# A change to a kernel

A Trainium2 kernel in Tile for eight cores. Each change is traced through the code before it is run; then its result is given, and at the end why.

## The inputs

From the reference program:

~~~python
D_MODEL = 1024
BATCH = 1
SEQ = 512
DEPTH = 1
PLE_DIM = 256
N_HEADS = 8
HEAD_DIM = 64
N_KV_HEADS = 2
HEADS_PER_GROUP = N_HEADS // N_KV_HEADS
L_CMP = 32
D_STRIDE = 16
CMP_HIDDEN = 256
L_SLC = 64
N_SEL = 16
WINDOW = 512
Q_BLOCK = 128
N_BUCKETS = 32
MAX_EXACT = N_BUCKETS // 2
MAX_DISTANCE = 128
D_CONV = D_MODEL // 2
CONV_WIDTH = 31
D_FF = 2816
FFN_CONV_WIDTH = 3
EPS = 1e-6
NEG = -1e30
FORCE = 1e4
N_CONV_IN = 2 * D_CONV
N_Q = N_HEADS * HEAD_DIM
N_KV = 6 * N_KV_HEADS * HEAD_DIM
N_NSA_GATE = 3 * N_HEADS
N_MERGE = 2 * D_MODEL
N_IN = N_CONV_IN + N_Q + N_KV + N_NSA_GATE + N_MERGE
kernel_name = "hybrid_conformer_nsa_gated_block"
_first_inputs = setup_float32
_narrow_inputs = setup_float32
~~~

The reference program's inputs, by name, type and shape, before any split over the cores:

~~~text
x: bfloat16 [1, 512, 1024]
p: bfloat16 [1, 1, 512, 256]
rel_bias: bfloat16 [32, 8]
norm_mix: bfloat16 [1, 1024]
w_in: bfloat16 [1, 1024, 4376]
conv_dw_w: bfloat16 [1, 31, 512]
conv_dw_b: bfloat16 [1, 512]
conv_ln_g: bfloat16 [1, 512]
conv_ln_b: bfloat16 [1, 512]
w_conv_out: bfloat16 [1, 512, 1024]
cmp_pe_k: bfloat16 [1, 32, 64]
cmp_pe_v: bfloat16 [1, 32, 64]
w_ck1: bfloat16 [1, 2048, 256]
w_ck2: bfloat16 [1, 256, 64]
w_cv1: bfloat16 [1, 2048, 256]
w_cv2: bfloat16 [1, 256, 64]
w_attn_out: bfloat16 [1, 512, 1024]
w_out: bfloat16 [1, 1024, 1024]
norm_ffn: bfloat16 [1, 1024]
w_up: bfloat16 [1, 1024, 5632]
ffn_dw_w: bfloat16 [1, 3, 5632]
ffn_dw_b: bfloat16 [1, 5632]
w_down: bfloat16 [1, 2816, 1024]
norm_ple: bfloat16 [1, 1024]
w_ple_gate: bfloat16 [1, 1024, 1024]
w_ple: bfloat16 [1, 256, 1024]
norm_final: bfloat16 [1024]
~~~

## The kernel

This version passes the check below.

~~~python
import numpy as np
import ml_dtypes
from concourse import mybir
import concourse.bass as bass
BF = mybir.dt.bfloat16
F32 = mybir.dt.float32
FR = mybir.dt.float32r
ALU = mybir.AluOpType
ACTF = mybir.ActivationFunctionType
AX = mybir.AxisListType
GROUPS = [list(range(8))]
W8 = ("core_a", "core_b", "hbm")
W4 = ("core_b", "hbm")
EPS = 1e-6
def input_shard_spec():
    return {
        "p": (None, None, W8, None),
        "rel_bias": (None, W8),
        "conv_dw_w": (None, None, W8),
        "conv_dw_b": (None, W8),
        "conv_ln_g": (None, W8),
        "conv_ln_b": (None, W8),
        "w_ck1": (None, None, W4),
        "w_cv1": (None, None, W4),
        "w_ck2": (None, W4, None),
        "w_cv2": (None, W4, None),
        "w_down": (None, W8, None),
    }
def _bias_onehot():
    u = np.arange(1040)
    dist = 511 - u
    n = np.maximum(dist, 0)
    nf = np.maximum(n, 16).astype(np.float32)
    large = 16 + (np.log(nf / np.float32(16)) / np.float32(np.log(8.0)) * np.float32(16)).astype(np.int32)
    large = np.minimum(large, 31)
    b = np.where(n < 16, n, large)
    oh = np.zeros((33, 1040), np.float32)
    oh[b, u] = 1.0
    oh[:, dist < 0] = 0.0
    oh[32, dist < 0] = 1.0
    return oh
def kernel(tc, ins, outs):
    nc = tc.nc
    out = outs[0]
    x = ins["x"]
    bf = ml_dtypes.bfloat16
    pp_ = np.arange(128)
    c_mat = nc.inline_tensor(np.hstack([
        np.eye(128), np.vstack([np.eye(64), np.eye(64)]),
        (pp_[:, None] % 64 == pp_[None, :] % 64) / 1024.0, np.eye(128)[::-1]]).astype(bf))
    c_hot = nc.inline_tensor(_bias_onehot().astype(bf))
    gm = np.zeros((8, 2), np.float32)
    gm[:4, 0] = 0.5
    gm[4:, 1] = 0.5
    c_gm = nc.inline_tensor(gm)
    MULT, ADD, SUB, MAX, POW = ALU.mult, ALU.add, ALU.subtract, ALU.max, ALU.pow
    V, A, P, T, S = nc.vector, nc.scalar, nc.gpsimd, nc.tensor, nc.sync
    def stt(out, in0, s, in1, op0, op1, eng=None, **kw):
        return (eng or V).scalar_tensor_tensor(out=out, in0=in0, scalar=s, in1=in1, op0=op0, op1=op1, **kw)
    def ts(out, in0, s1, s2=None, op0=MULT, op1=None, eng=None):
        if s2 is None:
            return (eng or V).tensor_scalar(out=out, in0=in0, scalar1=s1, scalar2=None, op0=op0)
        else:
            return (eng or V).tensor_scalar(out=out, in0=in0, scalar1=s1, scalar2=s2, op0=op0, op1=op1)
    def tt(out, in0, in1, op, eng=None):
        return (eng or V).tensor_tensor(out=out, in0=in0, in1=in1, op=op)
    with tc.sbuf_pool(name="sb", bufs=1) as pool, \
            tc.tile_pool(name="ps", bufs=1, space=bass.MemoryType.PSUM) as psp, \
            tc.tile_pool(name="dr", bufs=1, space=bass.MemoryType.DRAM) as drp:
        def sb(shape, dt, name, tag=None):
            return pool.tile(shape, dt, name=name, tag=tag or name)
        def pg(shape, dt, name):
            return psp.tile(shape, dt, name=name, tag="g", bufs=7)
        wps = psp.tile([128, 512], F32, name="wps", tag="w", bufs=1)
        def warm(lhs, rhs, n):
            for _ in range(n):
                T.matmul(wps[0:lhs.shape[1], 0:rhs.shape[1]], lhs, rhs, start=True, stop=True)
        def gate(dma, inst):
            tc.add_manual_dep(dma.ins, inst.ins.name, mybir.DependencyInfo(mybir.DependencyClass.Sync, mybir.DependencyReason.DATA), reason="pace bulk loads")
        def exchange(pairs, pattern, stream=None):
            with tc.collective(replica_groups=GROUPS, shared_outs=[d for d, _ in pairs], sems=1, stream=stream) as cc:
                (recv,) = cc.sems
                n = 0
                for d, s in pairs:
                    kw = {"repeat": pattern} if "S" not in pattern.split("->")[0] else {"rearrange": pattern}
                    n += cc.remote_dma_broadcast_einops(d, s, remote_sem=recv, **kw)
                cc.wait_inc(recv, n, acquire=[d for d, _ in pairs])
        mats = sb([128, 448], BF, "mats")
        eye = mats[:, 0:128]
        eye2 = mats[:, 128:192]
        rev = mats[:, 320:448]
        xr = sb([128, 4, 1024], BF, "xr")
        st1 = sb([8, 128], BF, "st1")
        st2 = sb([34, 64], BF, "st2")
        brow = sb([1, 64], BF, "brow")
        st3 = sb([32, 2, 64], BF, "st3")
        st4 = sb([8, 384], BF, "st4")
        hot = sb([33, 1040], BF, "hot")
        relc = sb([33, 1], BF, "relc")
        gmt = sb([128, 2], F32, "gmt")
        order = tc.manual_schedule()
        order.__enter__()
        wz = sb([128, 512], BF, "wz")
        V.memset(wz[:], 0.0)
        V.memset(relc[:], -1e30)
        A.dma_start(out=mats[:], in_=c_mat[:, :])
        A.dma_start(out=st1[:], in_=ins["norm_mix"][0].rearrange("(k p) -> k p", p=128))
        nc.scalar.preload_act_table_set("exp_and_others")
        for i in range(2):
            S.dma_start(out=xr[:, i, :], in_=x[0, 128 * i:128 * i + 128, :])
        S.dma_start(out=relc[0:32, :], in_=ins["rel_bias"][:, :])
        S.dma_start(out=hot[:], in_=c_hot[:, :])
        for i in range(2, 4):
            S.dma_start(out=xr[:, i, :], in_=x[0, 128 * i:128 * i + 128, :])
        warm(wz[:, 0:128], wz[:], 7)
        pid = nc.partition_id()
        gid = pid // 4
        o64 = gid * 64
        wi = ins["w_in"][0].rearrange("(k p) c -> p k c", p=128)
        zp_cm = tc.sbuf_pool(name="zp", bufs=1)
        zp = zp_cm.__enter__()
        def zt(shape, dt, name, tag=None):
            return zp.tile(shape, dt, name=name, tag=tag or name)
        r_kk = zt([128, 8, 2, 64], BF, "r_kk")
        r_q = zt([128, 8, 68], BF, "r_q")
        r_v = zt([128, 8, 2, 64], BF, "r_v")
        r_a = zt([128, 8, 2, 64], BF, "r_a")
        r_u = zt([128, 8, 2, 64], BF, "r_u")
        r_m = zt([128, 8, 256], BF, "r_m")
        r_c1 = zt([128, 32, 64], BF, "r_c1")
        r_c2 = zt([64, 2, 64], BF, "r_c2")
        w_kk = zt([128, 8, 2, 64], FR, "w_kk")
        w_q = zt([128, 8, 68], FR, "w_q")
        w_v = zt([128, 8, 2, 64], FR, "w_v")
        w_a = zt([128, 8, 2, 64], FR, "w_a")
        w_u = zt([128, 8, 2, 64], FR, "w_u")
        w_m = zt([128, 8, 256], FR, "w_m")
        wc1 = zt([128, 32, 64], FR, "wc1")
        wc2 = zt([64, 2, 64], FR, "wc2")
        xT = zt([128, 8, 512], FR, "xT")
        blk = zt([128, 32, 32], FR, "blk")
        for j in range(2):
            S.dma_start(out=r_kk[:, :, j, :], in_=wi[:, :, bass.ds(o64 + (1792 + 256 * j), 64)])
        S.dma_start(out=r_q[:, :, 0:64], in_=wi[:, :, bass.ds(pid * 64 + 1024, 64)])
        S.dma_start(out=r_q[:, :, 64:68], in_=wi[:, :, bass.ds(pid * 3 + 2304, 4)])
        for j in range(2):
            S.dma_start(out=r_a[:, :, j, :], in_=wi[:, :, bass.ds(o64 + (1536 + 128 * j), 64)])
        for j in range(2):
            S.dma_start(out=r_v[:, :, j, :], in_=wi[:, :, bass.ds(o64 + (1920 + 256 * j), 64)])
        P.dma_start(out=st2[0:31, :], in_=ins["conv_dw_w"][0])
        P.dma_start(out=st2[31:32, :], in_=ins["conv_dw_b"][:, :])
        P.dma_start(out=st2[32:33, :], in_=ins["conv_ln_g"][:, :])
        P.dma_start(out=st2[33:34, :], in_=ins["conv_ln_b"][:, :])
        P.dma_start(out=brow[:], in_=ins["conv_dw_b"][:, :])
        P.dma_start(out=st3[:, 0, :], in_=ins["cmp_pe_k"][0])
        P.dma_start(out=st3[:, 1, :], in_=ins["cmp_pe_v"][0])
        xo = sb([128, 512], BF, "xo")
        pr = sb([64, 256], BF, "pr")
        wco = sb([128, 4, 1024], BF, "wco")
        wao = sb([128, 4, 1024], BF, "wao")
        wout = sb([128, 8, 1024], BF, "wout")
        wpl = sb([128, 2, 1024], BF, "wpl")
        gf = sb([128, 512], BF, "gf")
        gp = sb([128, 512], BF, "gp")
        gl = sb([128, 512], BF, "gl")
        ones = sb([128, 128], FR, "ones")
        onesf = sb([128, 128], F32, "onesf")
        onesb = sb([1, 128], BF, "onesb")
        mhalf = sb([128, 4], F32, "mhalf")
        A2 = sb([128, 544], BF, "A2")
        rowv = sb([1, 1040], BF, "rowv")
        scr = drp.tile([1, 1040], BF, name="scr")
        tb = sb([128, 912], BF, "tb")
        gcol = sb([128, 8], F32, "gcol")
        ss = sb([128, 4], F32, "ss")
        junk = sb([128, 1024], BF, "junk", tag="shA")
        junk2 = sb([128, 1024], BF, "junk2", tag="shB")
        rst = sb([128, 4], F32, "rst")
        dg = sb([128, 4, 128], FR, "dg")
        eye4 = sb([4, 4], FR, "eye4")
        RB = sb([128, 512], F32, "RB")
        pe = sb([128, 32], F32, "pe")
        cw = sb([128, 34], F32, "cw")
        wv = sb([128, 16], BF, "wv")
        lng = sb([128, 2], F32, "lng")
        D = sb([128, 16, 64], BF, "D")
        kk = sb([128, 512], FR, "kk")
        qq = sb([128, 512], FR, "qq")
        za = sb([128, 512], FR, "za")
        vT = sb([128, 512], BF, "vT")
        vv = sb([128, 4, 128], BF, "vv")
        gT = sb([4, 512], FR, "gT")
        gt = sb([128, 4, 4], F32, "gt")
        hx = sb([64, 2, 32], F32, "hx")
        h2 = sb([64, 2, 32], F32, "h2")
        hg = sb([64, 2, 32], FR, "hg")
        ck = sb([64, 96], FR, "ck")
        cka = sb([64, 8, 96], FR, "cka")
        stl = sb([128, 8], F32, "stl")
        sta = sb([128, 8, 8], F32, "sta")
        gid_e = sb([64, 2, 64], FR, "gid_e")
        kc = sb([64, 32], FR, "kc")
        vc = sb([32, 64], BF, "vc")
        cm = sb([128, 4], F32, "cm")
        csum = sb([128, 4], F32, "csum")
        Pc = sb([128, 4, 32], BF, "Pc")
        rc = sb([128, 4], F32, "rc")
        cmask = sb([128, 1], F32, "cmask")
        PcT = sb([32, 4, 128], BF, "PcT")
        mgt = sb([128, 8, 2, 64], BF, "mgt")
        mga = sb([128, 8, 2, 64], BF, "mga")
        sred = sb([128, 8], F32, "sred")
        lv = sb([128, 4], F32, "lv")
        nmu = sb([128, 4], F32, "nmu")
        cn = sb([128, 4, 64], BF, "cn")
        a3 = sb([64, 512], BF, "a3")
        a3a = sb([128, 4, 64], BF, "a3a")
        oa = sb([128, 4, 64], BF, "oa")
        PR = [sb([128, 2, 512], BF, "PR%d" % i) for i in range(4)]
        PTs = [sb([128, 2, 512], BF, "PTs%d" % i) for i in range(2)]
        oT = sb([64, 512], BF, "oT")
        nm = sb([128, 4, 2], F32, "nm")
        sm = sb([128, 4, 2], F32, "sm")
        rs = sb([128, 4, 2], F32, "rs")
        dgs = sb([128, 4, 3, 128], BF, "dgs")
        foldr = sb([128, 128], FR, "foldr")
        V.memset(onesf[:], 1.0)
        V.memset(onesb[:], 1.0)
        V.memset(mhalf[:], -0.5)
        V.memset(wv[:], 0.0)
        V.memset(blk[:, :, 31:32].bitcast(F32), 0.0)
        V.memset(ck[:].bitcast(F32), 0.0)
        V.memset(st4[:, 352:384], 0.0)
        V.memset(cmask[:], 1.0)
        V.memset(A2[:], 0.0)
        V.tensor_copy(ones[:], onesf[:])
        V.tensor_copy(foldr[:], mats[:, 192:320])
        V.tensor_copy(eye4[:], eye[0:4, 0:4])
        P.affine_select(out=cmask[:], in_=cmask[:], compare_op=ALU.is_ge, fill=0.0, base=-31, pattern=[[0, 1]], channel_multiplier=1)
        def sq(i, eng):
            if eng is A:
                A.activation(junk[:], xr[:, i, :], ACTF.Square, accum_out=ss[:, i:i + 1])
            else:
                stt(junk2[:], xr[:, i, :], 1.0, xr[:, i, :], MULT, MULT, accum_out=ss[:, i:i + 1])
        sq(0, A)
        pt = pg([128, 8], BF, "ptg")
        T.transpose(pt[:], st1[:], eye[0:8, 0:8])
        V.tensor_copy(gcol[:], pt[:])
        def xt(h, k2):
            pt = pg([128, 2, 256], BF, "ptx")
            for j in range(2):
                for i in range(2):
                    T.transpose(pt[:, j, 128 * i:128 * i + 128], xr[:, 2 * h + i, 128 * (2 * k2 + j):128 * (2 * k2 + j) + 128], eye)
            for j in range(2):
                k = 2 * k2 + j
                if j == 0:
                    ts(xT[:, k, 256 * h:256 * h + 256], pt[:, j], gcol[:, k:k + 1])
                else:
                    A.activation(xT[:, k, 256 * h:256 * h + 256], pt[:, j], ACTF.Copy, scale=gcol[:, k:k + 1])
        for k2 in range(4):
            xt(0, k2)
        pbs = []
        for o, n in ((0, 512), (512, 512), (1024, 16)):
            ps = pg([1, 512], F32, "pbias")
            T.matmul(ps[:, 0:n], relc[:], hot[:, o:o + n], start=True, stop=True)
            pbs.append((ps, o, n))
        for b_, (ps, o, n) in enumerate(pbs):
            (A.copy if b_ != 1 else V.tensor_copy)(rowv[:, o:o + n], ps[:, 0:n])
        P.tensor_copy(w_kk[:, 0:4], r_kk[:, 0:4])
        P.dma_start(out=scr[:, :], in_=rowv[:])
        for k2 in range(4):
            xt(1, k2)
        V.tensor_copy(w_kk[:, 4:8], r_kk[:, 4:8])
        sq(1, V)
        sq(2, A)
        sq(3, A)
        P.tensor_copy(w_q[:], r_q[:])
        P.tensor_copy(w_a[:], r_a[:])
        ts(rst[:], ss[:], 1.0 / 1024, EPS, MULT, ADD)
        tt(rst[:], rst[:], mhalf[:], POW, eng=P)
        sf = scr[:, :]
        P.dma_start(out=tb[:], in_=bass.AP(sf.tensor, sf.offset, [[1, 128], [1, 912]]))
        for j in range(2):
            S.dma_start(out=r_u[:, :, j, :], in_=wi[:, :, bass.ds(pid * 64 + 512 * j, 64)])
        S.dma_start(out=r_c1[0:64, :, :], in_=ins["w_ck1"][0].rearrange("(l d) h -> d l h", d=64))
        S.dma_start(out=r_c1[64:128, :, :], in_=ins["w_cv1"][0].rearrange("(l d) h -> d l h", d=64))
        S.dma_start(out=r_c2[:, 0, :], in_=ins["w_ck2"][0])
        S.dma_start(out=r_c2[:, 1, :], in_=ins["w_cv2"][0])
        S.dma_start(out=gmt[:], in_=c_gm[bass.ds(pid, 1), :].broadcast_to([128, 2]))
        S.dma_start(out=r_m[:], in_=wi[:, :, bass.ds(pid * 256 + 2328, 256)])
        P.tensor_copy(w_v[:], r_v[:])
        def zmm(wk, name, m=128):
            ps = pg([128, 512], F32, name)
            for k in range(8):
                T.matmul(ps[0:m, :], wk(k), xT[:, k, :], start=k == 0, stop=k == 7)
            return ps
        def fl(w):
            return lambda k: w[:, k].rearrange("p j c -> p (j c)")
        zkk = zmm(fl(w_kk), "zkk")
        pt = pg([64, 34], BF, "ptc")
        T.transpose(pt[:], st2[:], eye[0:34, 0:34])
        V.tensor_copy(cw[0:64, :], pt[:])
        V.tensor_copy(cw[64:128, :], pt[:])
        ts(wv[0:64, :], cw[0:64, 0:31:2], 0.5)
        ts(wv[64:128, 1:16], cw[64:128, 1:31:2], 0.5)
        ts(lng[:], cw[:, 32:34], 0.5)
        pt = pg([128, 32], BF, "ptp")
        T.transpose(pt[:], st3[:].rearrange("l j d -> l (j d)"), eye[0:32, 0:32])
        V.tensor_copy(pe[:], pt[:])
        zq = zmm(lambda k: w_q[:, k], "zq", 68)
        for i in range(4):
            ts(dg[:, i, :], eye, rst[:, i:i + 1])
        zza = pg([128, 512], F32, "zza")
        prb = pg([128, 512], F32, "prb")
        for k in range(8):
            if k == 3:
                for i in range(4):
                    g_w = T.matmul(prb[:, 128 * i:128 * i + 128], ones[:], dg[:, i, :], start=True, stop=True)
            T.matmul(zza[:], fl(w_a)(k), xT[:, k, :], start=k == 0, stop=k == 7)
        A.copy(RB[:], prb[:])
        def bulk(g, out, in_):
            gate(S.dma_start(out=out, in_=in_), g)
        for w, nm_ in ((wco, "w_conv_out"), (wao, "w_attn_out")):
            for q in range(4):
                bulk(g_w, out=w[:, q, :], in_=ins[nm_][0].rearrange("(r g p) c -> g r p c", g=4, p=16)[q])
        def ld_out(g, q):
            bulk(g, out=wout[:, 2 * q:2 * q + 2, :], in_=ins["w_out"][0].rearrange("(k p) c -> p k c", p=128)[:, 2 * q:2 * q + 2, :])
        ld_out(g_w, 0)
        ld_out(g_w, 1)
        P.tensor_copy(w_u[:], r_u[:])
        tt(kk[:], zkk[:], RB[:], MULT)
        stt(qq[0:64, :], zq[0:64, :], 0.125, RB[0:64, :], MULT, MULT)
        A.copy(qq[64:128, :], qq[0:64, :])
        tt(gT[:], zq[64:68, :], RB[64:68, :], MULT)
        zzv = zmm(fl(w_v), "zzv")
        P.tensor_copy(wc1[:, 0:16], r_c1[:, 0:16])
        tt(za[:], zza[:], RB[:], MULT)
        zav = za[:].rearrange("p (c l) -> p c l", l=16)
        P.tensor_copy(wc1[:, 16:32], r_c1[:, 16:32])
        for q in range(2):
            tt(blk[:, 16 * q:16 * q + 16, 0:31], zav[:, q:q + 31, :].rearrange("p c l -> p l c"),
               pe[:, 16 * q:16 * q + 16].unsqueeze(2).to_broadcast([128, 16, 31]), ADD, eng=(V, P)[q])
        P.tensor_copy(wc2[:], r_c2[:])
        tt(D[:], eye2.unsqueeze(1).to_broadcast([128, 16, 64]), wv[:].unsqueeze(2).to_broadcast([128, 16, 64]), MULT, eng=P)
        sps = {}
        def scores(i):
            n = 128 * (i + 1)
            sp = [pg([128, 512], F32, "sps%d" % b) for b in range(2)]
            sps[i] = sp
            for b in range(2):
                T.matmul(sp[b][:, 0:n], qq[64 * b:64 * b + 64, 128 * i:128 * i + 128], kk[64 * b:64 * b + 64, 0:n], start=True, stop=False)
            for b in range(2):
                T.matmul(sp[b][:, 0:n], rev, tb[:, 384 - 128 * i:384 - 128 * i + n], start=False, stop=True)
        def softmax(i):
            n = 128 * (i + 1)
            for b in range(2):
                V.tensor_reduce(out=nm[:, i, b:b + 1], in_=sps[i][b][:, 0:n], axis=AX.X, op=MAX, negate=True)
                A.activation(PR[i][:, b, 0:n], sps[i][b][:, 0:n], ACTF.Exp, bias=nm[:, i, b:b + 1], accum_out=sm[:, i, b:b + 1])
        def scales(i):
            V.reciprocal(rs[:, i, :], sm[:, i, :])
            tt(rs[:, i, :], rs[:, i, :], gt[:, i, 1:3], MULT)
            for b in range(2):
                ts(dgs[:, i, b, :], eye, rs[:, i, b:b + 1])
        def transp(i):
            n = 128 * (i + 1)
            pts = PTs[i % 2]
            for b in range(2):
                ps = pg([128, 512], F32, "pPT")
                for j in range(i + 1):
                    T.matmul(ps[:, 128 * j:128 * j + 128], PR[i][:, b, 128 * j:128 * j + 128], dgs[:, i, b, :], start=True, stop=True)
                if b == 0:
                    V.tensor_copy(pts[:, b, 0:n], ps[:, 0:n])
                else:
                    A.copy(pts[:, b, 0:n], ps[:, 0:n])
        def values(i):
            for b in range(2):
                for j in range(i + 1):
                    T.matmul(po[:, 128 * i:128 * i + 128], vv[:, j, 64 * b:64 * b + 64], PTs[i % 2][:, b, 128 * j:128 * j + 128], start=i == 0 and b == 0 and j == 0, stop=False)
        def mergegate(j):
            ps = zmm(lambda k: w_m[:, k, 128 * j:128 * j + 128], "zm%d" % j)
            tmp = sb([128, 512], F32, "mtmp%d" % j, tag="sh" + "CD"[j])
            tt(tmp[:], ps[:], RB[:], MULT)
            A.activation(mgt[:, :, j, :], tmp[:].rearrange("p (s f) -> p s f", s=8), ACTF.Tanh, scale=0.5)
        scores(0)
        softmax(0)
        pgt = pg([128, 4, 4], F32, "pgt")
        for i in range(4):
            T.matmul(pgt[:, i, :], gT[:, 128 * i:128 * i + 128], eye4[:], start=True, stop=True)
        A.activation(gt[:], pgt[:], ACTF.Tanh, scale=0.5)
        zzu = zmm(fl(w_u), "zu")
        tt(vT[:], zzv[:], RB[:], MULT)
        ts(gt[:], gt[:], 0.5, 0.5, MULT, ADD)
        scales(0)
        pvt = pg([128, 4, 128], BF, "pvt")
        for i in range(4):
            T.transpose(pvt[:, i, :], vT[:, 128 * i:128 * i + 128], eye)
        A.copy(vv[:], pvt[:])
        uz = sb([128, 512], F32, "uz", tag="shA")
        tu = sb([64, 512], F32, "tu", tag="shB")
        tt(uz[:], zzu[:], RB[:], MULT)
        A.activation(tu[:], uz[64:128, :], ACTF.Tanh, scale=0.5)
        scores(1)
        ph = [pg([64, 32], F32, "ph%d" % j) for j in range(2)]
        for l in range(32):
            for j in range(2):
                T.matmul(ph[j][:], wc1[64 * j:64 * j + 64, l, :], blk[64 * j:64 * j + 64, l, :], start=l == 0, stop=l == 31)
        softmax(1)
        stt(A2[0:64, 32:544], tu[:], 1.0, uz[0:64, :], ADD, MULT)
        stt(A2[64:128, 33:544], tu[:, 0:511], 1.0, uz[0:64, 0:511], ADD, MULT)
        P.tensor_copy(w_m[:, :, 0:128], r_m[:, :, 0:128])
        P.tensor_copy(w_m[:, :, 128:256], r_m[:, :, 128:256])
        for j in range(2):
            V.tensor_copy(hx[:, j, :], ph[j][:])
        tt(h2[:], hx[:], hx[:], MULT)
        ts(h2[:], h2[:], 0.044715, 1.0, MULT, ADD)
        tt(h2[:], h2[:], hx[:], MULT)
        A.activation(h2[:], h2[:], ACTF.Tanh, scale=0.7978845608028654)
        transp(0)
        scales(1)
        stt(hg[:], h2[:], 1.0, hx[:], ADD, MULT)
        pcv = pg([128, 4, 64], F32, "pcv")
        def conv(i):
            T.matmul(pcv[:, i, :], onesb[:], brow[:], start=True, stop=False)
            for m in range(16):
                T.matmul(pcv[:, i, :], A2[:, 2 + 2 * m + 128 * i:2 + 2 * m + 128 * i + 128], D[:, m, :], start=False, stop=m == 15)
        conv(0)
        conv(1)
        pk = pg([64, 96], F32, "pk")
        T.matmul(pk[:, 0:32], wc2[:, 0, :], hg[:, 0, :], start=True, stop=True)
        g_pk = T.matmul(pk[0:32, 32:96], hg[:, 1, :], wc2[:, 1, :], start=True, stop=True)
        A.copy(ck[:, 0:32], pk[:, 0:32])
        A.copy(ck[0:32, 32:96], pk[0:32, 32:96])
        exchange([(cka[:], ck[:])], "R p f -> S p R f", "ck")
        scores(2)
        softmax(2)
        conv(2)
        conv(3)
        sqt = sb([128, 4, 64], F32, "sqt", tag="shC")
        V.tensor_reduce(out=stl[:, 0:4], in_=pcv[:], axis=AX.X, op=ADD)
        A.activation(sqt[:], pcv[:], ACTF.Square)
        transp(1)
        V.tensor_reduce(out=stl[:, 4:8], in_=sqt[:], axis=AX.X, op=ADD)
        exchange([(sta[:], stl[:])], "R p f -> S p R f", "st")
        ld_out(g_pk, 2)
        ld_out(g_pk, 3)
        for h in range(2):
            bulk(g_pk, out=xo[64 * h:64 * h + 64, :], in_=x[0, bass.ds(pid * 64, 64), 512 * h:512 * h + 512])
        bulk(g_pk, out=pr[:], in_=ins["p"][0, 0])
        bulk(g_pk, out=wpl[:], in_=ins["w_ple"][0].rearrange("(k p) c -> p k c", p=128))
        po = pg([64, 512], F32, "po")
        values(0)
        scores(3)
        values(1)
        mergegate(0)
        scales(2)
        softmax(3)
        transp(2)
        values(2)
        for j in range(2):
            ts(gid_e[:, j, :], eye[0:64, 0:64], gmt[0:64, j:j + 1])
        pk2 = pg([64, 96], F32, "pk2")
        for r in range(8):
            g_bulk = T.matmul(pk2[:], gid_e[:, r // 4, :], cka[:, r, :], start=r == 0, stop=r == 7)
        for nm_, t in (("norm_ffn", gf), ("norm_ple", gp), ("norm_final", gl)):
            src = ins[nm_]
            for h in range(2):
                v = src[0:1, 512 * h:512 * h + 512] if nm_ != "norm_final" else src[512 * h:512 * h + 512].unsqueeze(0)
                bulk(g_bulk, out=t[64 * h:64 * h + 64, :], in_=v.broadcast_to([64, 512]))
        for gv in range(2):
            bulk(g_bulk, out=st4[3 * gv:3 * gv + 3, 0:352], in_=ins["ffn_dw_w"][0][:, bass.ds(pid * 352 + 2816 * gv, 352)])
            bulk(g_bulk, out=st4[6 + gv:7 + gv, 0:352], in_=ins["ffn_dw_b"][:, bass.ds(pid * 352 + 2816 * gv, 352)])
        V.tensor_copy(kc[:], pk2[:, 0:32])
        V.tensor_copy(vc[:], pk2[0:32, 32:96])
        scales(3)
        pcb = pg([128, 4, 32], F32, "pcb")
        for i in range(4):
            T.matmul(pcb[:, i, :], qq[0:64, 128 * i:128 * i + 128], kc[:], start=True, stop=False)
            T.matmul(pcb[:, i, :], rev, tb[:, 415 - 128 * i:415 - 128 * i + 497:16], start=False, stop=True)
        transp(3)
        V.tensor_reduce(out=cm[:], in_=pcb[:], axis=AX.X, op=MAX, negate=True)
        for i in range(4):
            A.activation(Pc[:, i, :], pcb[:, i, :], ACTF.Exp, bias=cm[:, i:i + 1], accum_out=csum[:, i:i + 1])
        V.tensor_reduce(out=sred[:], in_=sta[:].rearrange("p r f -> p f r"), axis=AX.X, op=ADD)
        ts(sred[:], sred[:], 1.0 / 512)
        tt(lv[:], sred[:, 0:4], sred[:, 0:4], MULT)
        stt(lv[:], sred[:, 4:8], EPS, lv[:], ADD, SUB)
        tt(lv[:], lv[:], mhalf[:], POW, eng=P)
        mergegate(1)
        exchange([(mga[:].rearrange("p r j f -> p r (j f)"), mgt[:].rearrange("p s j f -> p s (j f)"))], "R p S f -> S p R f", "mg")
        V.reciprocal(rc[:], csum[:])
        tt(rc[:], rc[:], gt[:, :, 0], MULT)
        tt(rc[:, 0:1], rc[:, 0:1], cmask[:], MULT)
        ppc = pg([32, 4, 128], F32, "pPc")
        for i in range(4):
            ts(dgs[:, i, 2, :], eye, rc[:, i:i + 1])
            T.matmul(ppc[:, i, :], Pc[:, i, :], dgs[:, i, 2, :], start=True, stop=True)
        stt(nmu[:], sred[:, 0:4], -1.0, lv[:], MULT, MULT)
        for i in range(4):
            A.activation(cn[:, i, :], pcv[:, i, :], ACTF.Identity, scale=lv[:, i:i + 1], bias=nmu[:, i:i + 1])
        V.tensor_copy(PcT[:], ppc[:])
        pcn = pg([64, 512], BF, "pcn")
        for i in range(4):
            T.transpose(pcn[:, 128 * i:128 * i + 128], cn[:, i, :], eye)
        ld = sb([64, 512], F32, "ld", tag="shA")
        th = sb([64, 512], F32, "th", tag="shB")
        A.activation(th[:], pcn[:], ACTF.Tanh, scale=lng[0:64, 0:1], bias=lng[0:64, 1:2])
        ts(ld[:], pcn[:], lng[0:64, 0:1], lng[0:64, 1:2], MULT, ADD)
        stt(a3[:], th[:], 1.0, ld[:], ADD, MULT)
        exchange([(a3a[:, g], a3[16 * g:16 * g + 16].rearrange("p (s f) -> p s f", s=8)) for g in range(4)], "R p S f -> S (R p) f", "a3")
        values(3)
        for i in range(4):
            T.matmul(po[:, 128 * i:128 * i + 128], vc[:], PcT[:, i, :], start=False, stop=i == 3)
        V.tensor_copy(oT[:, 0:256], po[:, 0:256])
        A.copy(oT[:, 256:512], po[:, 256:512])
        exchange([(oa[:, g], oT[16 * g:16 * g + 16].rearrange("p (s f) -> p s f", s=8)) for g in range(4)], "R p S f -> S (R p) f")
        y0 = sb([128, 8, 64], F32, "y0", tag="shC")
        y1 = sb([128, 8, 64], F32, "y1", tag="shD")
        yT = sb([128, 8, 64], BF, "yT")
        ya, yc = [], []
        for lst, w, src in ((yc, wco, a3a), (ya, wao, oa)):
            for h in range(2):
                ps = pg([128, 4, 64], F32, "ya")
                lst.append(ps)
                for d in range(4):
                    for r in range(4):
                        T.matmul(ps[:, d, :], w[:, r, 512 * h + 128 * d:512 * h + 128 * d + 128], src[:, r, :], start=r == 0, stop=r == 3)
        for h in range(2):
            d = slice(4 * h, 4 * h + 4)
            stt(y1[:, d], mga[:, 2 * h:2 * h + 2].rearrange("p r j f -> p (r j) f"), 1.0, yc[h][:], ADD, MULT)
        for h in range(2):
            d = slice(4 * h, 4 * h + 4)
            stt(y0[:, d], mga[:, 4 + 2 * h:6 + 2 * h].rearrange("p r j f -> p (r j) f"), 1.0, ya[h][:], ADD, MULT)
            g_up = tt(yT[:, d], y1[:, d], y0[:, d], ADD)
        def rowmm(lhs, w, nk, name, kmap=lambda k: k):
            ps = pg([128, 512], F32, name)
            for k in range(nk):
                for h in range(2):
                    T.matmul(ps[64 * h:64 * h + 64, :], lhs[:, k, :], w[:, kmap(k), 512 * h:512 * h + 512], start=k == 0, stop=k == nk - 1)
            return ps
        x1 = sb([128, 512], F32, "x1")
        px = rowmm(yT, wout, 8, "px1")
        zp_cm.__exit__(None, None, None)
        with tc.sbuf_pool(name="fp", bufs=1, reuse_waits="tile") as fp:
            def ft(shape, dt, name, tag=None):
                return fp.tile(shape, dt, name=name, tag=tag or name)
            wup = ft([128, 8, 704], BF, "wup")
            for q in range(2):
                for gv in range(2):
                    gate(S.dma_start(out=wup[:, 4 * q:4 * q + 4, 352 * gv:352 * gv + 352],
                                     in_=ins["w_up"][0].rearrange("(k p) c -> p k c", p=128)[:, 4 * q:4 * q + 4, bass.ds(pid * 352 + 2816 * gv, 352)]), g_up)
            wdn = ft([128, 3, 1024], BF, "wdn")
            wpg = ft([128, 8, 1024], BF, "wpg")
            jk = ft([128, 512], F32, "jk")
            def rstd(xt, name):
                s2 = ft([128, 2], FR, name + "s")
                with nc.allow_low_precision(reason="sums of squares feed a float32r matmul"):
                    for h in range(2):
                        A.activation(jk[:, 256 * h:256 * h + 256], xt[:, 256 * h:256 * h + 256], ACTF.Square, accum_out=s2[:, h:h + 1])
                return rfin(s2, name)
            def rfin(s2, name):
                ps = pg([128, 2], F32, name + "p")
                T.matmul(ps[:], foldr[:], s2[:], start=True, stop=True)
                rr = ft([128, 1], F32, name + "r")
                pv = ft([128, 2], F32, name + "v")
                V.tensor_copy(pv[:], ps[:])
                ts(rr[:], pv[:, 0:1], pv[:, 1:2], EPS, ADD, ADD)
                tt(rr[:], rr[:], mhalf[:, 0:1], POW, eng=P)
                return rr
            def normT(xt, g, name):
                xg = ft([128, 512], FR, name + "g", tag="xg")
                rr = rstd(xt, name)
                tt(xg[:], xt[:], g[:], MULT)
                dr = ft([128, 128], FR, name + "d", tag="ndg")
                ts(dr[:], eye, rr[:])
                outs_ = []
                for q in range(2):
                    ps = pg([128, 256], F32, name + "t")
                    for j in range(2):
                        T.matmul(ps[:, 128 * j:128 * j + 128], xg[:, 256 * q + 128 * j:256 * q + 128 * j + 128], dr[:], start=True, stop=True)
                    o = ft([128, 4, 64], BF, name + "o%d" % q)
                    if q == 0:
                        V.tensor_copy(o[:].rearrange("p k r -> p (k r)"), ps[:])
                    else:
                        A.copy(o[:].rearrange("p k r -> p (k r)"), ps[:])
                    outs_.append(o)
                return outs_
            kmap = [0, 4, 1, 5, 2, 6, 3, 7]
            for h in range(2):
                c = slice(256 * h, 256 * h + 256)
                stt(x1[:, c], px[:, c], 0.5, xo[:, c], MULT, ADD)
            warm(yT[:, 0:2].rearrange("p d r -> p (d r)"), yT[:, 0:4].rearrange("p d r -> p (d r)"), 9)
            hT = normT(x1, gf, "n1")
            gelu_w = ft([1, 2], F32, "gelu_w")
            A.activation(gelu_w[:], x1[0:1, 0:2], ACTF.Gelu_apprx_tanh)
            hall = [ft([128, 8, 256], BF, "hall%d" % q) for q in range(2)]
            with tc.collective(replica_groups=GROUPS, shared_outs=[t[:] for t in hall], sems=2) as cc:
                n = [cc.remote_dma_broadcast_einops(hall[q][:], hT[q][:].rearrange("p k r -> p (k r)"), remote_sem=cc.sems[q], repeat="R p f -> S p R f") for q in range(2)]
                for q in range(2):
                    cc.wait_inc(cc.sems[q], n[q], acquire=[hall[q][:]])
            hav = [t[:].rearrange("p R (k r) -> p R k r", k=4) for t in hall]
            fw = ft([128, 3, 8], F32, "fw")
            pt = pg([128, 3, 8], BF, "ptf")
            for t in range(3):
                T.transpose(pt[:, t, :], st4[:, 128 * t:128 * t + 128], eye[0:8, 0:8])
            V.tensor_copy(fw[:], pt[:])
            pT = ft([128, 2, 64], BF, "pT")
            pt = pg([128, 2, 64], BF, "ptpl")
            for k in range(2):
                T.transpose(pt[:, k, :], pr[:, 128 * k:128 * k + 128], eye[0:64, 0:64])
            V.tensor_copy(pT[:], pt[:])
            ppl = ft([128, 512], F32, "ppl")
            pq = rowmm(pT, wpl, 2, "pple")
            ts(ppl[:], pq[:], 0.5)
            warm(hT[1][:, 0:2].rearrange("p k r -> p (k r)"), hT[1][:].rearrange("p k r -> p (k r)"), 5)
            act = ft([128, 3, 512], BF, "act")
            res = {}
            def upmm(ps, t, gv, q):
                m = 128 if t < 2 else 96
                for k in range(4):
                    T.matmul(ps[0:m, :], wup[:, kmap[4 * q + k], 352 * gv + 128 * t:352 * gv + 128 * t + m], hav[q][:, :, k, :], start=q == 0 and k == 0, stop=q == 1 and k == 3)
            def upevac(ps, t, gv):
                m = 128 if t < 2 else 96
                ac = ft([128, 512], F32, "ac%d%d" % (t, gv), tag="ac%d" % ((2 * t + gv) % 4))
                ev = A.activation(ac[0:m], ps[0:m], ACTF.Identity, bias=fw[0:m, t, 6 + gv:7 + gv], scale=fw[0:m, t, 3 * gv + 2:3 * gv + 3])
                stt(ac[0:m, 1:512], ps[0:m, 0:511], fw[0:m, t, 3 * gv + 1:3 * gv + 2], ac[0:m, 1:512], MULT, ADD)
                stt(ac[0:m, 2:512], ps[0:m, 0:510], fw[0:m, t, 3 * gv:3 * gv + 1], ac[0:m, 2:512], MULT, ADD)
                res[t, gv] = ac
                return ev
            def upact(t):
                m = 128 if t < 2 else 96
                A.activation(res[t, 0][0:m], res[t, 0][0:m], ACTF.Gelu_apprx_tanh)
                tt(act[0:m, t, :], res[t, 0][0:m], res[t, 1][0:m], MULT)
            pu = {}
            for gv in range(2):
                pu[gv] = pg([128, 512], F32, "pup")
                upmm(pu[gv], 0, gv, 0)
            for gv in range(2):
                upmm(pu[gv], 0, gv, 1)
                g_dn = upevac(pu[gv], 0, gv)
            upact(0)
            gate(S.dma_start(out=wdn[:, 0:2, :], in_=ins["w_down"][0][0:256, :].rearrange("(k p) c -> p k c", p=128)), g_dn)
            gate(S.dma_start(out=wdn[0:96, 2, :], in_=ins["w_down"][0][256:352, :]), g_dn)
            for q in range(4):
                gate(S.dma_start(out=wpg[:, 2 * q:2 * q + 2, :], in_=ins["w_ple_gate"][0].rearrange("(k p) c -> p k c", p=128)[:, 2 * q:2 * q + 2, :]), g_dn)
            for t in range(1, 3):
                for gv in range(2):
                    ps = pg([128, 512], F32, "pup")
                    for q in range(2):
                        upmm(ps, t, gv, q)
                    upevac(ps, t, gv)
                upact(t)
            ds_ = [ft([128, 8, 256], BF, "ds%d" % q) for q in range(2)]
            dr_ = [ft([128, 8, 256], BF, "dr%d" % q) for q in range(2)]
            pd = {}
            def dn01(q, u):
                pdt = pg([128, 2, 256], F32, "pdn")
                pd[q, u] = pdt
                for t in range(2):
                    for j in range(2):
                        s = 2 * u + j
                        for h in range(2):
                            T.matmul(pdt[64 * h:64 * h + 64, j, :], act[:, t, 64 * s:64 * s + 64], wdn[:, t, 512 * h + 256 * q:512 * h + 256 * q + 256],
                                     start=t == 0 and j == 0, stop=False)
            def dn2(q, u):
                for j in range(2):
                    s = 2 * u + j
                    for h in range(2):
                        T.matmul(pd[q, u][64 * h:64 * h + 64, j, :], act[0:96, 2, 64 * s:64 * s + 64], wdn[0:96, 2, 512 * h + 256 * q:512 * h + 256 * q + 256],
                                 start=False, stop=j == 1)
                (V.tensor_copy if u % 2 == 0 else A.copy)(ds_[q][:, 2 * u:2 * u + 2, :], pd[q, u][:])
            for q, n_ in ((0, 4), (1, 3)):
                for u in range(n_):
                    dn01(q, u)
            for u in range(4):
                dn2(0, u)
            dn01(1, 3)
            for u in range(4):
                dn2(1, u)
            with tc.collective(replica_groups=GROUPS, shared_outs=[t[:] for t in dr_], sems=2) as cc:
                n = [cc.remote_dma_broadcast_einops(dr_[q][:], ds_[q][:], remote_sem=cc.sems[q], rearrange="R p S f -> S p R f") for q in range(2)]
                for q in range(2):
                    cc.wait_inc(cc.sems[q], n[q], acquire=[dr_[q][:]])
            x2 = ft([128, 512], F32, "x2")
            xg2 = ft([128, 512], BF, "xg2")
            s2 = ft([128, 2], FR, "n2s")
            xnT = {}
            pgl = pg([128, 512], F32, "pgl")
            def gatemm(q):
                for k in range(4 * q, 4 * q + 4):
                    for h in range(2):
                        T.matmul(pgl[64 * h:64 * h + 64, :], xnT[q][:, k % 4, :], wpg[:, kmap[k], 512 * h:512 * h + 512], start=k == 0, stop=k == 7)
            warm(ds_[1][:, 0, 0:128], ds_[1][:, 0, :], 8)
            for q in range(2):
                c = slice(256 * q, 256 * q + 256)
                px2 = pg([128, 256], F32, "px2")
                for r in range(8):
                    T.matmul(px2[:], eye, dr_[q][:, r, :], start=r == 0, stop=r == 7)
                if q == 1:
                    gatemm(0)
                tt(x2[:, c], px2[:], x1[:, c], ADD)
                with nc.allow_low_precision(reason="sums of squares feed a float32r matmul"):
                    A.activation(jk[:, c], x2[:, c], ACTF.Square, accum_out=s2[:, q:q + 1])
                tt(xg2[:, c], x2[:, c], gp[:, c], MULT)
                ps = pg([128, 256], BF, "ptn")
                for j in range(2):
                    T.transpose(ps[:, 128 * j:128 * j + 128], xg2[:, 256 * q + 128 * j:256 * q + 128 * j + 128], eye)
                xnT[q] = ft([128, 4, 64], BF, "xnT%d" % q)
                V.tensor_copy(xnT[q][:].rearrange("p k r -> p (k r)"), ps[:])
            rr2 = rfin(s2, "n2")
            gatemm(1)
            rh2 = ft([128, 1], F32, "rh2")
            ts(rh2[:], rr2[:], 0.5)
            tg = ft([128, 512], F32, "tg", tag="ac0")
            x3 = ft([128, 512], F32, "x3", tag="ac1")
            for h in range(2):
                c = slice(256 * h, 256 * h + 256)
                A.activation(tg[:, c], pgl[:, c], ACTF.Tanh, scale=rh2[:])
                stt(x3[:, c], tg[:, c], 1.0, ppl[:, c], ADD, MULT)
                tt(x3[:, c], x3[:, c], x2[:, c], ADD)
            rr = rstd(x3, "n3")
            xgl = ft([128, 512], F32, "xgl", tag="ac2")
            tt(xgl[:], x3[:], gl[:], MULT)
            fin = [ft([128, 256], BF, "fin%d" % q) for q in range(2)]
            fall = [ft([128, 8, 256], BF, "fall%d" % q, tag="hall%d" % q) for q in range(2)]
            for q in range(2):
                ts(fin[q][:], xgl[:, 256 * q:256 * q + 256], rr[:])
            with tc.collective(replica_groups=GROUPS, shared_outs=[t[:] for t in fall], sems=2) as cc:
                n = [cc.remote_dma_broadcast_einops(fall[q][:], fin[q][:], remote_sem=cc.sems[q], repeat="R p f -> S p R f") for q in range(2)]
                for q in range(2):
                    cc.wait_inc(cc.sems[q], n[q], acquire=[fall[q][:]])
            for q in range(2):
                for h in range(2):
                    o = 512 * h + 256 * q
                    (S if h == 0 else A).dma_start(out=out[0, :, o:o + 256].rearrange("(R r) c -> r R c", r=64), in_=fall[q][64 * h:64 * h + 64])
        order.__exit__(None, None, None)
~~~

## The check

Each version is built for the chip and then run in the instruction-level simulator with its race detector on. The run must end, and the outputs must be finite and agree with the reference within bounds. A version can fail by a data race, a semaphore race, a deadlock, NaN or inf, wrong values, a read of memory that it has not written, or a refusal by the build. The simulator fills memory that was never written with NaN and refuses most reads of bytes that still belong to an earlier tile. Tile gives a tile its slot at its first write; tiles of one tag take their slots in the order in which the code first writes them, while other ready work may be reordered; a deadlock over slots is found when the kernel is built. The race detector takes semaphore waits and drains, with what follows from them, as order. Queue order serves between TensorE's matmuls and transposes, except in the row-tile case below; on another engine it does not order a compute instruction's write after an earlier compute instruction's read, whatever the distance. It also counts as data races, when nothing orders them, two engines on one PSUM bank and 32-partition quadrant, reads included; two matmuls from different row tiles of one tiling mode into one bank and quadrant; and two Pool instructions in which different Q7 cores both read or both write the same 16 partitions, the cores being counted from each operand's start partition. A wait on an engine's compute instruction covers its earlier compute instructions. Most reads of SBUF or PSUM bytes last written under another tensor's name are refused, padding included.

## Change 1, to the kernel above

~~~diff
--- before.py
+++ after.py
@@ -394,21 +394,26 @@
         pvt = pg([128, 4, 128], BF, "pvt")
         for i in range(4):
             T.transpose(pvt[:, i, :], vT[:, 128 * i:128 * i + 128], eye)
-        A.copy(vv[:], pvt[:])
         uz = sb([128, 512], F32, "uz", tag="shA")
         tu = sb([64, 512], F32, "tu", tag="shB")
         tt(uz[:], zzu[:], RB[:], MULT)
         A.activation(tu[:], uz[64:128, :], ACTF.Tanh, scale=0.5)
         scores(1)
+        softmax(1)
+        P.tensor_copy(w_m[:, :, 0:128], r_m[:, :, 0:128])
+        P.tensor_copy(w_m[:, :, 128:256], r_m[:, :, 128:256])
+        scores(2)
+        softmax(2)
+        stt(A2[0:64, 32:544], tu[:], 1.0, uz[0:64, :], ADD, MULT)
+        P.tensor_copy(A2[64:128, 33:544], A2[0:64, 32:543])
+        A.copy(vv[:], pvt[:])
+        scales(1)
         ph = [pg([64, 32], F32, "ph%d" % j) for j in range(2)]
         for l in range(32):
             for j in range(2):
                 T.matmul(ph[j][:], wc1[64 * j:64 * j + 64, l, :], blk[64 * j:64 * j + 64, l, :], start=l == 0, stop=l == 31)
-        softmax(1)
-        stt(A2[0:64, 32:544], tu[:], 1.0, uz[0:64, :], ADD, MULT)
-        stt(A2[64:128, 33:544], tu[:, 0:511], 1.0, uz[0:64, 0:511], ADD, MULT)
-        P.tensor_copy(w_m[:, :, 0:128], r_m[:, :, 0:128])
-        P.tensor_copy(w_m[:, :, 128:256], r_m[:, :, 128:256])
+        scales(2)
+        scores(3)
         for j in range(2):
             V.tensor_copy(hx[:, j, :], ph[j][:])
         tt(h2[:], hx[:], hx[:], MULT)
@@ -416,8 +421,8 @@
         tt(h2[:], h2[:], hx[:], MULT)
         A.activation(h2[:], h2[:], ACTF.Tanh, scale=0.7978845608028654)
         transp(0)
-        scales(1)
         stt(hg[:], h2[:], 1.0, hx[:], ADD, MULT)
+        softmax(3)
         pcv = pg([128, 4, 64], F32, "pcv")
         def conv(i):
             T.matmul(pcv[:, i, :], onesb[:], brow[:], start=True, stop=False)
@@ -431,14 +436,18 @@
         A.copy(ck[:, 0:32], pk[:, 0:32])
         A.copy(ck[0:32, 32:96], pk[0:32, 32:96])
         exchange([(cka[:], ck[:])], "R p f -> S p R f", "ck")
-        scores(2)
-        softmax(2)
+        transp(1)
+        for j in range(2):
+            ts(gid_e[:, j, :], eye[0:64, 0:64], gmt[0:64, j:j + 1])
+        scales(3)
         conv(2)
         conv(3)
+        po = pg([64, 512], F32, "po")
+        values(0)
+        values(1)
         sqt = sb([128, 4, 64], F32, "sqt", tag="shC")
         V.tensor_reduce(out=stl[:, 0:4], in_=pcv[:], axis=AX.X, op=ADD)
         A.activation(sqt[:], pcv[:], ACTF.Square)
-        transp(1)
         V.tensor_reduce(out=stl[:, 4:8], in_=sqt[:], axis=AX.X, op=ADD)
         exchange([(sta[:], stl[:])], "R p f -> S p R f", "st")
         ld_out(g_pk, 2)
@@ -447,17 +456,7 @@
             bulk(g_pk, out=xo[64 * h:64 * h + 64, :], in_=x[0, bass.ds(pid * 64, 64), 512 * h:512 * h + 512])
         bulk(g_pk, out=pr[:], in_=ins["p"][0, 0])
         bulk(g_pk, out=wpl[:], in_=ins["w_ple"][0].rearrange("(k p) c -> p k c", p=128))
-        po = pg([64, 512], F32, "po")
-        values(0)
-        scores(3)
-        values(1)
-        mergegate(0)
-        scales(2)
-        softmax(3)
         transp(2)
-        values(2)
-        for j in range(2):
-            ts(gid_e[:, j, :], eye[0:64, 0:64], gmt[0:64, j:j + 1])
         pk2 = pg([64, 96], F32, "pk2")
         for r in range(8):
             g_bulk = T.matmul(pk2[:], gid_e[:, r // 4, :], cka[:, r, :], start=r == 0, stop=r == 7)
@@ -471,12 +470,11 @@
             bulk(g_bulk, out=st4[6 + gv:7 + gv, 0:352], in_=ins["ffn_dw_b"][:, bass.ds(pid * 352 + 2816 * gv, 352)])
         V.tensor_copy(kc[:], pk2[:, 0:32])
         V.tensor_copy(vc[:], pk2[0:32, 32:96])
-        scales(3)
+        transp(3)
         pcb = pg([128, 4, 32], F32, "pcb")
         for i in range(4):
             T.matmul(pcb[:, i, :], qq[0:64, 128 * i:128 * i + 128], kc[:], start=True, stop=False)
             T.matmul(pcb[:, i, :], rev, tb[:, 415 - 128 * i:415 - 128 * i + 497:16], start=False, stop=True)
-        transp(3)
         V.tensor_reduce(out=cm[:], in_=pcb[:], axis=AX.X, op=MAX, negate=True)
         for i in range(4):
             A.activation(Pc[:, i, :], pcb[:, i, :], ACTF.Exp, bias=cm[:, i:i + 1], accum_out=csum[:, i:i + 1])
@@ -485,34 +483,37 @@
         tt(lv[:], sred[:, 0:4], sred[:, 0:4], MULT)
         stt(lv[:], sred[:, 4:8], EPS, lv[:], ADD, SUB)
         tt(lv[:], lv[:], mhalf[:], POW, eng=P)
-        mergegate(1)
-        exchange([(mga[:].rearrange("p r j f -> p r (j f)"), mgt[:].rearrange("p s j f -> p s (j f)"))], "R p S f -> S p R f", "mg")
+        values(2)
+        mergegate(0)
         V.reciprocal(rc[:], csum[:])
         tt(rc[:], rc[:], gt[:, :, 0], MULT)
         tt(rc[:, 0:1], rc[:, 0:1], cmask[:], MULT)
+        stt(nmu[:], sred[:, 0:4], -1.0, lv[:], MULT, MULT)
+        for i in range(4):
+            A.activation(cn[:, i, :], pcv[:, i, :], ACTF.Identity, scale=lv[:, i:i + 1], bias=nmu[:, i:i + 1])
         ppc = pg([32, 4, 128], F32, "pPc")
         for i in range(4):
             ts(dgs[:, i, 2, :], eye, rc[:, i:i + 1])
             T.matmul(ppc[:, i, :], Pc[:, i, :], dgs[:, i, 2, :], start=True, stop=True)
-        stt(nmu[:], sred[:, 0:4], -1.0, lv[:], MULT, MULT)
-        for i in range(4):
-            A.activation(cn[:, i, :], pcv[:, i, :], ACTF.Identity, scale=lv[:, i:i + 1], bias=nmu[:, i:i + 1])
-        V.tensor_copy(PcT[:], ppc[:])
+        values(3)
         pcn = pg([64, 512], BF, "pcn")
         for i in range(4):
             T.transpose(pcn[:, 128 * i:128 * i + 128], cn[:, i, :], eye)
+        V.tensor_copy(PcT[:, 0:2], ppc[:, 0:2])
+        A.copy(PcT[:, 2:4], ppc[:, 2:4])
+        for i in range(4):
+            T.matmul(po[:, 128 * i:128 * i + 128], vc[:], PcT[:, i, :], start=False, stop=i == 3)
         ld = sb([64, 512], F32, "ld", tag="shA")
         th = sb([64, 512], F32, "th", tag="shB")
         A.activation(th[:], pcn[:], ACTF.Tanh, scale=lng[0:64, 0:1], bias=lng[0:64, 1:2])
         ts(ld[:], pcn[:], lng[0:64, 0:1], lng[0:64, 1:2], MULT, ADD)
         stt(a3[:], th[:], 1.0, ld[:], ADD, MULT)
         exchange([(a3a[:, g], a3[16 * g:16 * g + 16].rearrange("p (s f) -> p s f", s=8)) for g in range(4)], "R p S f -> S (R p) f", "a3")
-        values(3)
-        for i in range(4):
-            T.matmul(po[:, 128 * i:128 * i + 128], vc[:], PcT[:, i, :], start=False, stop=i == 3)
+        A.copy(oT[:, 256:512], po[:, 256:512])
         V.tensor_copy(oT[:, 0:256], po[:, 0:256])
-        A.copy(oT[:, 256:512], po[:, 256:512])
         exchange([(oa[:, g], oT[16 * g:16 * g + 16].rearrange("p (s f) -> p s f", s=8)) for g in range(4)], "R p S f -> S (R p) f")
+        mergegate(1)
+        exchange([(mga[:].rearrange("p r j f -> p r (j f)"), mgt[:].rearrange("p s j f -> p s (j f)"))], "R p S f -> S p R f", "mg")
         y0 = sb([128, 8, 64], F32, "y0", tag="shC")
         y1 = sb([128, 8, 64], F32, "y1", tag="shD")
         yT = sb([128, 8, 64], BF, "yT")
~~~

### Trace

1. Hunks in order.
 - Hunk 1: `A.copy(vv[:], pvt[:])` moves later. softmax(1), the two `w_m` casts and scores(2)/softmax(2) come earlier. The second `A2` stt becomes `P.tensor_copy(A2[64:128, 33:544], A2[0:64, 32:543])`. scales(1), scales(2) and scores(3) surround the `ph` loop (tag "g").
 - Hunk 2: softmax(3) follows `hg`; scales(1) leaves.
 - Hunk 3: transp(1), `gid_e`, scales(3), `po`, values(0) and values(1) move around conv(2), conv(3).
 - Hunk 4: the old block goes; transp(2) stays.
 - Hunk 5: transp(3) moves before `pcb`.
 - Hunk 6: values(2), mergegate(0), `nmu`/`cn`, values(3), a split `PcT` copy (V and A on `ppc`), swapped `oT` copies; mergegate(1) and the "mg" exchange go last.

2. Do the seven "g" slots still suffice? At pvt, zzu and pvt are live. At scores(1), uz has released zzu: pvt+2=3. At scores(2), softmax(1) is issued: 3. `A.copy(vv[:], pvt[:])` frees pvt, then ph 2 + sps3 2 = 4. hx frees ph, transp(0) adds 2: 4. After softmax(3), pcv and pk: 2. transp(1): at most pcv, pk, 2. po joins; transp(2) reaches 4, pk2 makes 3 after evacuation. transp(3): pcv, po, 2. Then pcb, zm0, ppc and pcn stay under 7. No tile needs a release that stands behind it in its own queue.

3. Are `PTs[i % 2]` overwritten early? transp(0) fills PTs[0], transp(1) PTs[1]; values(0) and values(1) read both before transp(2) and transp(3) rewrite them. values(2) reads PTs[0] after transp(3), which only touched PTs[1]. Contents are right for i=0, 1, 2, 3.

4. Is `po` accumulation intact? Its only `start` is i=0, b=0, j=0, still first. Later columns find clear bits and overwrite, then add; the last four vc matmuls follow values(3). pcv's groups each finish before the next start, so the bank-wide clearing of bits that the Trainium skill describes under PSUM harms no open group.

5. Do `PcT` and `oT` put two engines on one bank? V reads `ppc[:, 0:2]`, A reads `ppc[:, 2:4]`: one bank, same quadrant. These are accesses of one tracked PSUM tile, which Tile serializes by bank. No conflict remains.

6. Shared tags: sqt, mtmp0, y0 on shC and mtmp1, y1 on shD keep their order; uz and ld on shA, tu and th on shB too. `mgt` is filled by mergegate(0) and (1) before the "mg" exchange, and `mga` is first read in y1 after it. dgs slices 1, 2, 3 are written before transp(1), (2), (3), and sm before each scales. Nothing is read unwritten.

7. Does the Pool copy give the right values? A2[64+d, 33+t] = A2[d, 32+t] for t=0..510, the same as the removed stt. Input and output are SBUF, 64×511 each, and the read follows V's write of A2[0:64], a tracked dependency. PSUM is not touched.

8. Which Q7 cores does it use? The check counts cores from each operand's start partition. Input starts at 0: cores 0 to 3 read 0–63. Output starts at 64: core 0 writes 64–79, up to core 3 on 112–127. Its queue neighbour is `P.tensor_copy(w_m[:, :, 128:256], r_m[:, :, 128:256])`, start 0 with 128 partitions: core 4 writes 64–79, core 7 writes 112–127. Different cores write the same 16 partitions in two Pool instructions, which the check counts as a race unless ordered.

9. Is there an order? The Trainium skill, on the GPSIMD engine, says consecutive Pool instructions are not a barrier between cores: core 0 may start the next while core 4 still writes. The copy waits for V's stt on `A2[0:64, 32:544]`, which follows `tu`, `uz` and softmax(2). None of these reads `w_m`; its first reader is mergegate(0), far later. No shared tile links `w_m` and `A2`, so data tracking has no reason for a wait. The D product, also 128 partitions on Pool, is first read by conv(0), after this copy, so it is equally unordered.

10. Later Pool work, `tt(lv[:], lv[:], mhalf[:], POW, eng=P)`, is ordered: lv comes from sta, stl, pcv and the convs, which read A2.

11. Weighing: slots, values and tags close. The Pool copy shifted by 64 partitions against the `w_m` casts stays open on the printed lines. Whether the builder adds a wait there is not shown. The forecast is a data race between Pool instructions.

Verdict before the run: it fails with a data race (chance of passing: 30 in 100).

### Result

The version passed the check.

## Why change 1 passed

A near version was refused by the build:

~~~text
ValueError: I-484: Engine Pool is invalid for TensorScalarPtr instruction. Must be DVE. A scalar_tensor_tensor runs only on the Vector engine (DVE), and the compiler refuses the program. Use nc.vector.scalar_tensor_tensor
~~~

From that version to this one:

~~~diff
--- before.py
+++ after.py
@@ -401,5 +401,4 @@
         scores(1)
         softmax(1)
-        stt(A2[64:128, 33:544], tu[:, 0:511], 1.0, uz[0:64, 0:511], ADD, MULT, eng=P)
         P.tensor_copy(w_m[:, :, 0:128], r_m[:, :, 0:128])
         P.tensor_copy(w_m[:, :, 128:256], r_m[:, :, 128:256])
@@ -407,4 +406,5 @@
         softmax(2)
         stt(A2[0:64, 32:544], tu[:], 1.0, uz[0:64, :], ADD, MULT)
+        P.tensor_copy(A2[64:128, 33:544], A2[0:64, 32:543])
         A.copy(vv[:], pvt[:])
         scales(1)
~~~

The most fragile new access is `P.tensor_copy(A2[64:128, 33:544], A2[0:64, 32:543])`. It replaces a Vector `scalar_tensor_tensor`.

Its values hold. Both sides are 64 by 511, and the preceding `stt(A2[0:64, 32:544], ...)` writes the source, a tracked dependency. Column 32 of the lower half keeps the zero of `V.memset(A2[:], 0.0)`. Both operands are in SBUF, so Pool may take them.

The near version computed that half with `stt(..., eng=P)` and was refused: I-484 says a scalar_tensor_tensor runs only on the Vector engine. The rule comes from the message. Making the Pool instruction a plain copy of the finished half removes the illegal opcode.

The copy also shifts Q7 cores: core 0 writes partitions 64 to 79, which core 4 writes in the `w_m` casts. The check text counts such an unordered pair as a race, so the pass means the pair was ordered. No printed dependency orders it. Likely the framework, which generates all semaphores, put a wait between these Pool instructions; the emitted wait is not shown. The Trainium skill's GPSIMD page makes such a wait the remedy for a read of another core's output. No run on a chip is shown.

Elsewhere, the PSUM slots stay within seven, and the two `ppc` readers share one tracked tile, whose accesses are serialized.

The trace in hindsight. Step 9 went wrong. "No shared tile links `w_m` and `A2`, so data tracking has no reason for a wait" assumed that waits arise only from shared tiles. The core arithmetic of step 8 is right, and so is the statement that Pool instructions are not a barrier. But apart from the collectives' counts, the kernel writes no semaphore: the waits between this core's engines are generated, those of the manual dependencies in `gate` included. Whether the generator also covers differing Q7 core maps was the question to settle, and step 9 answered it with the absence of a shared tile.

The printed code shows that both casts and the copy are ordinary tracked Pool instructions, outside any critical section, where generated waits apply. That supports a wait but does not display it.

The claim about `D` fails the same way: its first reader at conv(0) does not show that the pair is unordered. Step 11 carries the same assumption into its forecast of a race, although its remark that the builder's wait is not shown is true. Steps 2 to 7 recount correctly, and no second fault was named.

To carry over. When a change moves a Vector operation to Pool, check first that Pool has that instruction. Where input and output start on different partitions, check the Q7 core map against neighbouring Pool writes, and ask whether generated waits cover it before calling a race.
